# Expert-weight streaming without parked prefetch, plus rescheduled routing sums, PE filler matmuls and load order

A Trainium2 kernel in raw Bass, reviewed for correctness before it was run.

## The reference

~~~python
import jax, jax.numpy as jnp
from jax import lax
import numpy as np
D_MODEL = 1024
BATCH = 1
SEQ = 256
DEPTH = 1
DEC_BATCH = 8
DEC_SEQ = 4
PAST_LEN = 2048
PAGE_SIZE = 128
CHUNK = 128
A_GROUPS = 8
A_WIDTH = D_MODEL
A_GROUP_DIM = A_WIDTH // A_GROUPS
CONV_CH = D_MODEL
CONV_WIDTH = 31
N_EXPERTS = 32
TOP_K = 4
D_EXPERT = D_MODEL
SWIGLU_LIMIT = 7.0
SWIGLU_ALPHA = 1.702
EXPERT_BLOCK = 128
EPS = 1e-5
PROJ_COLS = 2 * A_WIDTH + 2 * CONV_CH + 2 * D_MODEL
kernel_name = "gated_chunk_gmlp_conformer_moe_step"
def rmsnorm(x, g):
    xf = x.astype(jnp.float32)
    y = xf * lax.rsqrt(jnp.mean(xf * xf, axis=-1, keepdims=True) + EPS)
    return (y * g.astype(jnp.float32)).astype(x.dtype)
def layernorm(x, g, b):
    xf = x.astype(jnp.float32)
    mu = jnp.mean(xf, axis=-1, keepdims=True)
    var = jnp.mean(jnp.square(xf - mu), axis=-1, keepdims=True)
    y = (xf - mu) * lax.rsqrt(var + EPS)
    return (y * g.astype(jnp.float32) + b.astype(jnp.float32)).astype(x.dtype)
def chunk_spatial_mix(v, w_s, b_s):
    bsz, t, _ = v.shape
    t_pad = -(-t // CHUNK) * CHUNK
    vp = jnp.pad(v, ((0, 0), (0, t_pad - t), (0, 0)))
    vp = vp.reshape(bsz, t_pad // CHUNK, CHUNK, A_GROUPS, A_GROUP_DIM)
    mask = jnp.tril(jnp.ones((CHUNK, CHUNK), dtype=bool))
    w = jnp.where(mask[None], w_s, jnp.zeros((), w_s.dtype)).astype(v.dtype)
    s = jnp.einsum('gij,bcjgd->bcigd', w, vp) + b_s.T.astype(v.dtype)[None, None, :, :, None]
    return s.reshape(bsz, t_pad, A_WIDTH)[:, :t]
def token_mixers(h, conv_buf, w_in, ln_v_g, ln_v_b, w_spatial, b_spatial, w_branch_a,
                 conv_w, conv_b, ln_conv_g, ln_conv_b, w_branch_b, b_branch_b,
                 b_gate_a, b_gate_b, w_out):
    p = jnp.einsum('btd,dk->btk', h, w_in)
    c0 = A_WIDTH
    c1 = 2 * A_WIDTH
    c2 = c1 + CONV_CH
    c3 = c2 + CONV_CH
    c4 = c3 + D_MODEL
    u_a, v_a, c_val, c_gate, g_a, g_b = jnp.split(p, [c0, c1, c2, c3, c4], axis=-1)
    u_a = jax.nn.gelu(u_a, approximate=False)
    v_a = layernorm(jax.nn.gelu(v_a, approximate=False), ln_v_g, ln_v_b)
    y_a = jnp.einsum('btk,kd->btd', u_a * chunk_spatial_mix(v_a, w_spatial, b_spatial), w_branch_a)
    glu = c_val * jax.nn.sigmoid(c_gate)
    padded = jnp.concatenate([conv_buf.astype(glu.dtype), glu], axis=1)
    conv = lax.conv_general_dilated(
        padded, conv_w[:, None, :].astype(padded.dtype), window_strides=(1,), padding='VALID',
        dimension_numbers=('NWC', 'WIO', 'NWC'), feature_group_count=CONV_CH) + conv_b
    y_b = jnp.einsum('btc,cd->btd', jax.nn.silu(layernorm(conv, ln_conv_g, ln_conv_b)), w_branch_b) + b_branch_b
    merged = jax.nn.sigmoid(g_a + b_gate_a) * y_a + jax.nn.sigmoid(g_b + b_gate_b) * y_b
    new_buf = padded[:, -(CONV_WIDTH - 1):]
    return jnp.einsum('btd,de->bte', merged, w_out), new_buf, v_a
def moe(h, w_router, b_router, w_up, b_up, w_down, b_down):
    bsz, t, d = h.shape
    n_tok = bsz * t
    x2 = h.reshape(n_tok, d)
    logits = jnp.einsum('td,de->te', x2.astype(jnp.float32), w_router.astype(jnp.float32)) + b_router.astype(jnp.float32)
    top_vals, top_idx = lax.top_k(logits, TOP_K)
    gates = jax.nn.softmax(top_vals, axis=-1)
    n_assign = n_tok * TOP_K
    flat_e = top_idx.reshape(-1).astype(jnp.int32)
    flat_tok = jnp.repeat(jnp.arange(n_tok, dtype=jnp.int32), TOP_K)
    flat_g = gates.reshape(-1)
    order = jnp.argsort(flat_e)
    sorted_e = flat_e[order]
    counts = jnp.bincount(flat_e, length=N_EXPERTS).astype(jnp.int32)
    start = jnp.cumsum(counts) - counts
    padded_counts = ((counts + EXPERT_BLOCK - 1) // EXPERT_BLOCK) * EXPERT_BLOCK
    padded_end = jnp.cumsum(padded_counts)
    padded_start = padded_end - padded_counts
    rank = jnp.arange(n_assign, dtype=jnp.int32) - start[sorted_e]
    dest = padded_start[sorted_e] + rank
    n_blk = -(-(n_assign + N_EXPERTS * (EXPERT_BLOCK - 1)) // EXPERT_BLOCK)
    n_rows = n_blk * EXPERT_BLOCK
    row_tok = jnp.zeros((n_rows,), jnp.int32).at[dest].set(flat_tok[order])
    row_gate = jnp.zeros((n_rows,), jnp.float32).at[dest].set(flat_g[order])
    block_expert = jnp.clip(
        jnp.searchsorted(padded_end, jnp.arange(n_blk, dtype=jnp.int32) * EXPERT_BLOCK, side='right'),
        0, N_EXPERTS - 1)
    xs = x2[row_tok].reshape(n_blk, EXPERT_BLOCK, d)
    def expert_block(args):
        xb, e = args
        gu = xb @ w_up[e] + b_up[e]
        gate, up = gu[:, :D_EXPERT], gu[:, D_EXPERT:]
        gate = jnp.minimum(gate, SWIGLU_LIMIT)
        up = jnp.clip(up, -SWIGLU_LIMIT, SWIGLU_LIMIT)
        act = (up + 1.0) * (gate * jax.nn.sigmoid(SWIGLU_ALPHA * gate))
        return act @ w_down[e] + b_down[e]
    out = lax.map(expert_block, (xs, block_expert)).reshape(n_rows, d)
    y = jax.ops.segment_sum(out * row_gate[:, None].astype(out.dtype), row_tok, num_segments=n_tok)
    return y.reshape(bsz, t, d).astype(h.dtype)
def layer(x, conv_buf, norm_mix_g, w_in, ln_v_g, ln_v_b, w_spatial, b_spatial, w_branch_a,
          conv_w, conv_b, ln_conv_g, ln_conv_b, w_branch_b, b_branch_b, b_gate_a, b_gate_b,
          w_out, norm_ffn_g, w_router, b_router, w_up, b_up, w_down, b_down):
    mix, new_buf, v_rows = token_mixers(
        rmsnorm(x, norm_mix_g), conv_buf, w_in, ln_v_g, ln_v_b, w_spatial, b_spatial, w_branch_a,
        conv_w, conv_b, ln_conv_g, ln_conv_b, w_branch_b, b_branch_b, b_gate_a, b_gate_b, w_out)
    x = x + mix
    x = x + moe(rmsnorm(x, norm_ffn_g), w_router, b_router, w_up, b_up, w_down, b_down)
    return x, new_buf, v_rows
def setup_inputs(seed: int = 0) -> dict:
    key = jax.random.key(seed)
    ks = iter(jax.random.split(key, 40))
    def nrm(shape, scale):
        return jax.random.normal(next(ks), shape, jnp.float32) * scale
    L, D, E, F = DEPTH, D_MODEL, N_EXPERTS, D_EXPERT
    return {
        "x_prompt": nrm((BATCH, SEQ, D), 1.0),
        "x_sample": nrm((DEC_BATCH, DEC_SEQ, D), 1.0),
        "cache_conv": nrm((L, DEC_BATCH, CONV_WIDTH - 1, CONV_CH), 0.5),
        "norm_mix_g": 1.0 + nrm((L, D), 0.02),
        "w_in": nrm((L, D, PROJ_COLS), D ** -0.5),
        "ln_v_g": 1.0 + nrm((L, A_WIDTH), 0.02),
        "ln_v_b": nrm((L, A_WIDTH), 0.02),
        "w_spatial": nrm((L, A_GROUPS, CHUNK, CHUNK), CHUNK ** -0.5),
        "b_spatial": 1.0 + nrm((L, A_GROUPS, CHUNK), 0.02),
        "w_branch_a": nrm((L, A_WIDTH, D), A_WIDTH ** -0.5),
        "conv_w": nrm((L, CONV_WIDTH, CONV_CH), CONV_WIDTH ** -0.5),
        "conv_b": nrm((L, CONV_CH), 0.02),
        "ln_conv_g": 1.0 + nrm((L, CONV_CH), 0.02),
        "ln_conv_b": nrm((L, CONV_CH), 0.02),
        "w_branch_b": nrm((L, CONV_CH, D), CONV_CH ** -0.5),
        "b_branch_b": nrm((L, D), 0.02),
        "b_gate_a": nrm((L, D), 0.02),
        "b_gate_b": nrm((L, D), 0.02),
        "w_out": nrm((L, D, D), D ** -0.5),
        "norm_ffn_g": 1.0 + nrm((L, D), 0.02),
        "w_router": nrm((L, D, E), D ** -0.5),
        "b_router": nrm((L, E), 0.01),
        "w_up": nrm((L, E, D, 2 * F), D ** -0.5),
        "b_up": nrm((L, E, 2 * F), 0.02),
        "w_down": nrm((L, E, F, D), F ** -0.5),
        "b_down": nrm((L, E, D), 0.02),
        "norm_final_g": 1.0 + nrm((D,), 0.02),
    }
def reference(x_prompt, x_sample, cache_conv, norm_mix_g, w_in, ln_v_g, ln_v_b, w_spatial,
              b_spatial, w_branch_a, conv_w, conv_b, ln_conv_g, ln_conv_b, w_branch_b,
              b_branch_b, b_gate_a, b_gate_b, w_out, norm_ffn_g, w_router, b_router, w_up,
              b_up, w_down, b_down, norm_final_g):
    xp, xs = x_prompt, x_sample
    conv_p, conv_s, v_s = [], [], []
    for l in range(DEPTH):
        lp = (norm_mix_g[l], w_in[l], ln_v_g[l], ln_v_b[l], w_spatial[l], b_spatial[l],
              w_branch_a[l], conv_w[l], conv_b[l], ln_conv_g[l], ln_conv_b[l], w_branch_b[l],
              b_branch_b[l], b_gate_a[l], b_gate_b[l], w_out[l], norm_ffn_g[l], w_router[l],
              b_router[l], w_up[l], b_up[l], w_down[l], b_down[l])
        buf0 = jnp.zeros((xp.shape[0], CONV_WIDTH - 1, CONV_CH), xp.dtype)
        xp, bp, _ = layer(xp, buf0, *lp)
        xs, bs, vs = layer(xs, cache_conv[l], *lp)
        conv_p.append(bp)
        conv_s.append(bs)
        v_s.append(vs)
    y_prompt = rmsnorm(xp, norm_final_g)
    y_sample = rmsnorm(xs, norm_final_g)
    conv_state_prompt = jnp.stack(conv_p)
    conv_state_sample = jnp.stack(conv_s)
    chunk_v_sample = jnp.stack(v_s)
    return (y_prompt, y_sample, conv_state_prompt, conv_state_sample, chunk_v_sample)
_drawn_inputs = setup_inputs
def setup_inputs(seed=0):
    import zlib
    import numpy as np
    out = dict(_drawn_inputs(seed))
    spreads = {}
    factors = {'b_gate_a': 3.257, 'b_up': 5.465, 'b_down': 6.231, 'norm_final_g': 2.784}
    for name, (base, spread) in spreads.items():
        noise = np.random.default_rng([zlib.crc32(name.encode()), seed]).standard_normal(out[name].shape)
        drawn = base * np.exp(spread * noise) if base else spread * noise
        out[name] = __import__('jax').numpy.asarray(drawn.astype(out[name].dtype))
    for name, factor in factors.items():
        out[name] = (out[name] * factor).astype(out[name].dtype)
    return out
~~~

## The kernel before

This version passed the check below.

Parts that the change does not touch are left out, as marked.

~~~python
import concourse.bass as bass
from concourse import mybir
from contextlib import ExitStack
F32 = mybir.dt.float32
I32 = mybir.dt.int32
ALU = mybir.AluOpType
ACT = mybir.ActivationFunctionType
AX = mybir.AxisListType
P = 128
D = 1024
KC = D // P
SEQ = 256
DB, DS = 8, 4
NS = DB * DS
T = SEQ + NS
NT = 3
ROWS = [P, P, NS]
W = 31
HIST = W - 1
SEG = HIST + DS
CB = HIST + SEQ + DB * SEG
G = 8
NE = 32
TOPK = 4
BLK = NE
QN = P // BLK
MAX_ROUNDS = -(-T // BLK)
MAX_ITEMS = NE + (T * TOPK) // BLK
COLUMN_MAX = MAX_ROUNDS * NE * NE - 1
FIXED = 2
SPREAD = 19
ROUND_BITS = 15 * NE
SLOTS = 12
SLOT = 2048
UP_SLOTS = 8
DOWN_SLOTS = SLOTS - UP_SLOTS
PARKED = 6
MIX_BLOCKS = 36
FILLS = MIX_BLOCKS // SLOTS
EPS = 1e-5
LIMIT = 7.0
ALPHA = 1.702
ABSENT = 4096.0
SENTINEL = 3.0e38
def token_slices(tt):
    return slice(tt * P, tt * P + ROWS[tt])
# ... lines 47 to 61 left out
def hybrid_layer(nc, a, out):
    with ExitStack() as ctx:
        def sb(name, shape, dt=F32):
            return ctx.enter_context(nc.sbuf_tensor(name, shape, dt))
        def sem(name):
            return ctx.enter_context(nc.semaphore(name))
# ... lines 68 to 84 left out
        WT = sb("WT", [P, G, P])
        WS = sb("WS", [NS, G, NS])
# ... lines 87 to 148 left out
        want8 = carve("prod", NT * 8).rearrange("p (t e) -> p t e", t=NT)
        mask = carve("prod", NT * NE).rearrange("p (t e) -> p t e", t=NT)
        gates = carve("prod", NT * NE).rearrange("p (t e) -> p t e", t=NT)
        rankm = carve("prod", NT * NE).rearrange("p (t e) -> p t e", t=NT)
        need = carve("prod", MAX_ROUNDS - 1, NE)
        key_row, less = (carve("prod", NE, NE) for _ in range(2))
        placed = carve("prod", 2 * NE, NE)
        key_col, rank, place, blocks = (carve("prod", 1, NE) for _ in range(4))
        ends, started, begins = (carve("prod", NE) for _ in range(3))
        item_place, item_expert, item_begin, item_column = (carve("prod", 1) for _ in range(4))
        parked = (big[:, 0:SLOT], big[:, SLOT:2 * SLOT], R1[:, 0:SLOT], R2[:, 0:SLOT], R4[:, 0:SLOT], R3[:, 0:SLOT])
        fing = spb[:].rearrange("p g i -> p (g i)")
        fingq = R3[:, SLOT:SLOT + 256]
        stageq = stage[:, 2, 0:256]
        banks = ctx.enter_context(nc.psum_tensor("banks", [P, 8, 512], F32))
        bank = [banks[:, i, :] for i in range(8)]
        UP, TB, XB, DN = bank[0:4]
        low, high = banks[:, 0:4, :], banks[:, 4:8, :]
        row_out = (high[:, :, 0:256], high[:, :, 256:512])
        tail_out = (high[:, :, 0:256], low[:, :, 0:256])
        Y0 = bank[4]
        slot_full = [sem(f"slot_full{k}") for k in range(SLOTS)]
        released = sem("released")
        parked_full = [sem(f"parked_full{k}") for k in range(PARKED)]
        vec_in, cw_in, cache_in, wsp_in, bup_in, lnv_in, wr_in = (
            sem(n) for n in ("vec_in", "cw_in", "cache_in", "wsp_in", "bup_in", "lnv_in", "wr_in"))
        x_in = [sem(f"x_in{tt}") for tt in range(NT)]
        xq_in = sem("xq_in")
        bdown_in, fing_in = sem("bdown_in"), sem("fing_in")
        stored, v_stored, st_stored = sem("stored"), sem("v_stored"), sem("st_stored")
        old_rows_stored = sem("old_rows_stored")
        up_used, down_used = sem("up_used"), sem("down_used")
        const_step, const_ready = sem("const_step"), sem("const_ready")
        pads_zero, history_zero = sem("pads_zero"), sem("history_zero")
# ... lines 183 to 224 left out
        NORM_MIX, GATE_A, GATE_B, B_B, CONV_B, LNC_G, LNC_B, NORM_FFN = range(8)
# ... lines 226 to 245 left out
        dev_inv = prod[:].rearrange("p b t k -> p (b t k)")[:, 0:T]
        def root(dst, src, scale, done=rooted):
            nc.scalar.activation(dst, src, ACT.Sqrt, bias=eps_col[0:src.shape[0], :], scale=scale
                                 ).then_inc(done, 1)
# ... lines 250 to 274 left out
        def _(sp):
            def load(dst, src, done):
                sp.dma_start(dst, src).then_inc(done, 16)
            def load_block(n):
                if n >= SLOTS:
                    sp.wait_ge(*mix_block_used(n - SLOTS))
                load(ring[:, n % SLOTS, :].rearrange("p (k n) -> p k n", k=KC if n < 32 else 2),
                     mix_block_source(n, a["w_in"], a["w_branch_a"], a["w_branch_b"], a["w_out"]),
                     slot_full[n % SLOTS])
            for tt in range(2):
                load(xt[:, tt, :], a["x_prompt"][0, tt * P:(tt + 1) * P, :], x_in[tt])
            load(xs_rows, a["x_sample"].rearrange("b t d -> (b t) d"), x_in[2])
            for v, name in enumerate(vec_names[4:8]):
                load(vecrows[(4 + v) * KC:(5 + v) * KC, :], a[name][0].rearrange("(c p) -> c p", p=P), vec_in)
            for n in range(4):
                load_block(n)
            cache = a["cache_conv"][0].rearrange("b h c -> (b h) c")
            for h in range(2):
                load(cache_rows[:, h, :], cache[h * 4 * HIST:(h + 1) * 4 * HIST, :], cache_in)
            load(cw_rows, a["conv_w"][0], cw_in)
            load(bup_rows, a["b_up"][0], bup_in)
            load(wsp, a["w_spatial"][0].rearrange("g i j -> i g j"), wsp_in)
            for n in range(4, 8):
                load_block(n)
            load(lnv_g, a["ln_v_g"].to_broadcast([P, D]), lnv_in)
            load(lnv_b, a["ln_v_b"].to_broadcast([P, D]), lnv_in)
            load(wr[:], a["w_router"][0].rearrange("(k p) e -> p k e", p=P), wr_in)
            load(br[:], a["b_router"].to_broadcast([P, NE]), wr_in)
            for n in range(8, SLOTS):
                load_block(n)
            for q in range(QN):
                load(xq[q * NS:(q + 1) * NS, :], a["x_sample"].rearrange("b t d -> (b t) d")[:, q * 256:(q + 1) * 256],
# ... lines 307 to 312 left out
            def load_slot(e, k):
                if k < UP_SLOTS:
                    src = a["w_up"][0, bass.ds(e, 1), k * P:(k + 1) * P, :].rearrange("e p n -> (e p) n")
                    dst = ring[:, k, :]
                else:
                    j = k - UP_SLOTS
                    src = a["w_down"][0, bass.ds(e, 1), j * 256:(j + 1) * 256, :].rearrange(
                        "e (p h) n -> p (e h n)", p=P)
                    dst = ring[:, k, :]
                sp.dma_start(dst, src).then_inc(slot_full[k], 16)
            def load_parked(e, k):
                src = a["w_up"][0, bass.ds(e, 1), k * P:(k + 1) * P, :].rearrange("e p n -> (e p) n")
                sp.dma_start(parked[k], src).then_inc(parked_full[k], 16)
            def release_parked(before):
                for k in range(PARKED):
                    sp.wait_ge(up_used, before * UP_SLOTS + (k + 1))
                    sp.sem_inc(released, 1)
            def load_up_rest(e, before):
                for k in range(PARKED, UP_SLOTS):
                    sp.wait_ge(up_used, before * UP_SLOTS + (k + 1))
                    load_slot(e, k)
            def load_down(e, before):
                for j in range(DOWN_SLOTS):
                    sp.wait_ge(down_used, before * DOWN_SLOTS + (j + 1))
                    load_slot(e, UP_SLOTS + j)
            def load_parked_again(place, after, ks):
                for k in ks:
                    sp.wait_ge(slot_full[k], place * 16 + 16 * FILLS)
                    load_parked(after, k)
            for k in range(UP_SLOTS):
                sp.wait_ge(*mix_block_used(MIX_BLOCKS - SLOTS + k))
                load_slot(0, k)
            sp.wait_ge(ya_evac, 2 * KC)
            for k in range(PARKED - 1):
                load_parked(1, k)
            for k in range(UP_SLOTS, SLOTS):
                sp.wait_ge(*mix_block_used(MIX_BLOCKS - SLOTS + k))
                load_slot(0, k)
            load_parked(1, PARKED - 1)
            sp.wait_ge(before_known, 1)
            with sp.Fori(1, NE - 1) as place:
                before = sp.value_load(items_before[0:1, bass.ds(place - 1, 1)], min_val=0, max_val=MAX_ITEMS)
                here = sp.value_load(order[0:1, bass.ds(place, 1)], min_val=0, max_val=NE - 1)
                after = sp.value_load(order[0:1, bass.ds(place + 1, 1)], min_val=0, max_val=NE - 1)
                release_parked(before)
                load_up_rest(here, before)
                load_parked_again(place + 1, after, range(0, 2))
                load_down(here, before)
                load_parked_again(place + 1, after, range(2, PARKED))
            before = sp.value_load(items_before[0:1, NE - 2:NE - 1], min_val=0, max_val=MAX_ITEMS)
            here = sp.value_load(order[0:1, NE - 1:NE], min_val=0, max_val=NE - 1)
            release_parked(before)
            load_up_rest(here, before)
            load_down(here, before)
            for tt in range(NT):
                sp.wait_ge(y_ready, tt + 1)
                if tt < 2:
                    sp.dma_start(out["y_prompt"][0, tt * P:(tt + 1) * P, :], xt[:, tt, :]).then_inc(stored, 16)
                else:
                    for q in range(QN):
                        sp.dma_start(out["y_sample"].rearrange("b t d -> (b t) d")[:, q * 256:(q + 1) * 256],
                                     xq[q * NS:(q + 1) * NS, :]).then_inc(stored, 16)
            sp.wait_ge(stored, 16 * (2 + QN))
# ... lines 376 to 379 left out
        def _(pool):
            nc.gpsimd.memset(cprompt[:, :, 0:HIST], 0.0).then_inc(history_zero, 1)
            nc.gpsimd.memset(ident[:], 0.0).then_inc(const_step, 1)
            nc.gpsimd.memset(ones[:], 1.0).then_inc(const_step, 1)
            nc.gpsimd.memset(below[:], 1.0).then_inc(const_step, 1)
            nc.gpsimd.memset(mean_w[:], 1.0 / D).then_inc(const_step, 1)
            nc.gpsimd.memset(bmask[:], 1.0).then_inc(const_step, 1)
            nc.gpsimd.memset(eps_col[:], EPS).then_inc(const_ready, 1)
            nc.gpsimd.iota(slot_ids[:], [[1, MAX_ROUNDS * BLK + BLK]], base=0, channel_multiplier=0,
                           allow_small_or_imprecise_dtypes=True).then_inc(const_step, 1)
            nc.gpsimd.iota(item_ids[:], [[0, 1]], base=0, channel_multiplier=1,
                           allow_small_or_imprecise_dtypes=True).then_inc(const_step, 1)
            nc.gpsimd.iota(key_bias[:], [[1, NE]], base=0, channel_multiplier=0,
                           allow_small_or_imprecise_dtypes=True).then_inc(order_step, 1)
            nc.gpsimd.memset(movable[:], 1.0).then_inc(order_step, 1)
            nc.gpsimd.memset(first_place[:], float(FIXED)).then_inc(order_step, 1)
            pool.wait_ge(const_step, 7)
            nc.gpsimd.affine_select(out=ident[:], in_=ident[:], compare_op=ALU.not_equal, fill=1.0, base=0,
                                    pattern=[[-1, P]], channel_multiplier=1).then_inc(const_ready, 1)
            nc.gpsimd.affine_select(out=below[:], in_=below[:], compare_op=ALU.is_gt, fill=0.0, base=0,
                                    pattern=[[1, P]], channel_multiplier=-1).then_inc(const_ready, 1)
            nc.gpsimd.affine_select(out=bmask[:], in_=bmask[:], compare_op=ALU.is_ge, fill=0.0, base=0,
                                    pattern=[[-DS, DB]], channel_multiplier=1).then_inc(const_step, 1)
            pool.wait_ge(const_step, 8)
            nc.gpsimd.affine_select(out=bmask[:], in_=bmask[:], compare_op=ALU.is_ge, fill=0.0, base=DS - 1,
                                    pattern=[[DS, DB]], channel_multiplier=-1).then_inc(const_ready, 1)
            pool.wait_ge(order_step, 3)
            nc.gpsimd.memset(key_bias[:, 0:FIXED], SENTINEL).then_inc(order_const, 1)
            nc.gpsimd.memset(movable[0:FIXED, :], 0.0).then_inc(order_const, 1)
            nc.gpsimd.tensor_copy(first_place[0:FIXED, :], item_ids[0:FIXED, :]).then_inc(order_const, 1)
            for r in range(NE - FIXED):
                p = (SPREAD * r + NE - FIXED - 1) % (NE - FIXED)
                ins = nc.gpsimd.memset(rank_at[:, p:p + 1], float(r))
            ins.then_inc(order_const, 1)
            pool.wait_ge(glu_ready, KC)
            nc.gpsimd.tensor_copy(glu_tail[:].rearrange("p c (b t) -> p c b t", b=DB),
                                  csample[:, :, :, HIST:SEG]).then_inc(tail_packed, 1)
            for_rows = a["cache_conv"][0, :, DS:HIST, :]
            pool.dma_start(out["conv_state_sample"][0, :, 0:HIST - DS, :], for_rows
                           ).then_inc(old_rows_stored, 16)
            pool.wait_ge(small_copied, 3)
            nc.gpsimd.affine_select(out=WT[:], in_=WT[:], compare_op=ALU.is_ge, fill=0.0, base=0,
                                    pattern=[[0, G], [1, P]], channel_multiplier=-1).then_inc(wt_masked, 1)
            pool.wait_ge(wr_in, 32)
            pool.wait_ge(evac_early, 1)
            nc.gpsimd.tensor_tensor(wr[:], wr[:], cols[:, NORM_FFN, :].unsqueeze(2).to_broadcast([P, KC, NE]), ALU.mult
                                    ).then_inc(wr_scaled, 1)
            for c in range(KC):
                if c >= 1:
                    pool.wait_ge(prod_used, c)
                for t in range(DS):
                    nc.gpsimd.tensor_tensor(prod[:, :, t, :], csample[:, c, :, t:t + W],
                                            convw[:, c:c + 1, :].to_broadcast([P, DB, W]), ALU.mult
                                            ).then_inc(prod_ready, 1)
            for e in range(1, NE):
                for k in range(PARKED):
                    pool.wait_ge(parked_full[k], 16 * e)
                    pool.wait_ge(released, (e - 1) * PARKED + k + 1)
                    for h in range(4):
                        ins = nc.gpsimd.tensor_copy(ring[:, k, h * 512:(h + 1) * 512], parked[k][:, h * 512:(h + 1) * 512])
                    ins.then_inc(slot_full[k], 16)
        @block.scalar
        def _(act):
            for v, name in enumerate(vec_names[0:4]):
                act.dma_start(vecrows[v * KC:(v + 1) * KC, :], a[name][0].rearrange("(c p) -> c p", p=P)
                              ).then_inc(vec_in, 16)
            act.wait_ge(pads_zero, 1)
            nc.scalar.activation(ss[:, 15:16], ss[:, 14:15], ACT.Sqrt)
            act.wait_ge(const_ready, 4)
            for tt in range(NT):
# ... lines 450 to 465 left out
            for n in range(4 * KC):
# ... lines 467 to 469 left out
                if kind == 0:
                    if c < 2:
                        act.wait_ge(glu_ready, KC - 1 + c)
                    else:
                        act.wait_ge(v_transposed, c - 1)
                    nc.scalar.activation(tmpc[:, c % 2, :], src, ACT.Gelu).then_inc(act_evac, 1)
                    if c >= 1:
                        copy_v(act, c - 1)
                elif kind == 1:
                    if c == 0:
                        copy_v(act, KC - 1)
                    if c == 0:
                        act.wait_ge(small_copied, 3)
                    nc.scalar.activation(uT[:, c, :], src, ACT.Gelu).then_inc(act_evac, 1)
                    if c == 0:
                        for h in range(2):
# ... lines 486 to 491 left out
                                           ).then_inc(st_ready, 1)
                        act.wait_ge(st_ready, 4)
                        act.dma_start(out["conv_state_prompt"][0, 0], st_rows[0:HIST, 0, :]).then_inc(st_stored, 16)
                        for b in range(DB):
                            act.dma_start(out["conv_state_sample"][0, b, HIST - DS:HIST, :],
                                          st_rows[b * DS:(b + 1) * DS, 1, :]).then_inc(st_stored, 16)
                elif kind == 2:
                    if c == 0:
                        act.wait_ge(st_stored, 16 * (1 + DB))
                    if c == 2:
                        act.wait_ge(v_stats, 1)
                        root(ss[:, 8:10], mv[:, 0:2, 1], 1.0)
                        root(ss[0:NS, 10:11], mv[0:NS, 2, 1:2], 1.0)
                    nc.scalar.activation(gaT[:, c, :], src, ACT.Sigmoid, bias=col(GATE_A, c)).then_inc(act_evac, 1)
                else:
                    if c == 0:
                        act.wait_ge(v_normed, NT)
                        act.wait_ge(centered, 1)
                        nc.scalar.activation(sq, conv, ACT.Square).then_inc(sq_ready, 1)
                    if c == 4:
                        act.wait_ge(var_ready, 1)
                        root(dev_inv, bank[5][:, 0:T], 1.0)
                    nc.scalar.activation(gbT[:, c, :], src, ACT.Sigmoid, bias=col(GATE_B, c)).then_inc(act_evac, 1)
            act.wait_ge(v_normed, NT)
            act.dma_start(out["chunk_v_sample"].rearrange("l b t d -> (l b t) d"), stage[0:NS, 2, :]
# ... lines 517 to 526 left out
            def square_rows(tt):
# ... lines 528 to 531 left out
                root(ss[:, 4 + tt:5 + tt], ss[:, tt:tt + 1], 1.0 / D, rooted2)
            act.wait_ge(ya_evac, 2 * KC)
            for q in range(QN):
                act.dma_start(out_sb[q * BLK:(q + 1) * BLK, :], a["b_down"][0, :, q * 256:(q + 1) * 256]
# ... lines 536 to 560 left out
            def take_raw(i):
                act.wait_ge(up_used, i * UP_SLOTS + UP_SLOTS)
                nc.scalar.copy(raw, UP[:, :]).then_inc(raw_ready, 1)
            def finish(i):
# ... lines 565 to 567 left out
                act.wait_ge(combT_turned, i + 1)
                nc.scalar.copy(combT, TB[:, 0:T]).then_inc(combT_ready, 1)
                act.wait_ge(down_used, i * DOWN_SLOTS + DOWN_SLOTS)
                nc.scalar.copy(out_sb, DN[:, 0:256]).then_inc(out_ready, 1)
            take_rows(0)
            act.wait_ge(gT_ready, 1)
            nc.scalar.copy(combT, TB[:, 0:T]).then_inc(combT_ready, 1)
            act.wait_ge(items_known, 1)
            bodies = act.value_load(n_bodies[0:1, 0:1], min_val=NE - 1, max_val=MAX_ITEMS - 1)
# ... lines 577 to 595 left out
        def _(dve):
            link = make_link(dve, dve_step)
            V = nc.vector
            V.memset(ss[:], 1.0).then_inc(pads_zero, 1)
            dve.wait_ge(const_ready, 4)
            V.tensor_copy(rep4[:], ident[0:DS, 0:DS].unsqueeze(1).to_broadcast([DS, DB, DS])
                          ).then_inc(ws_raw, 1)
            V.tensor_copy(below_q[:], below[0:NS, 0:NS].unsqueeze(1).to_broadcast([NS, QN, NS])).then_inc(row_mask, 1)
            V.tensor_reduce(same_row[:, 0, :], ident[:].rearrange("p (q t) -> p t q", q=QN), AX.X, ALU.add
                            ).then_inc(row_mask, 1)
            dve.wait_ge(row_mask, 2)
            V.tensor_copy(same_row[:, 1:QN, :], same_row[:, 0:1, :].to_broadcast([P, QN - 1, NS])).then_inc(row_mask, 1)
            for tt in range(NT):
                if tt == 2:
# ... lines 610 to 663 left out
            def convolve(pair, taps):
                for k in taps:
                    for c in pair:
# ... lines 667 to 670 left out
                        else:
                            dve.wait_ge(dve_step, link.count[0] - 1)
                            ins = V.scalar_tensor_tensor(acc, cprompt[:, c, k:k + SEQ], convw[:, c, k:k + 1], acc,
                                                         ALU.mult, ALU.add)
# ... lines 675 to 700 left out
            dve.wait_ge(conv_done, KC)
            dve.wait_ge(dve_step, link.count[0])
            V.tensor_reduce(tmpc[:, 0, :], conv.rearrange("p c t -> p t c"), AX.X, ALU.add).then_inc(conv_summed, 1)
            for tt in range(NT):
# ... lines 705 to 732 left out
            link(V.reciprocal(dev_inv, dev_inv))
            V.tensor_tensor(conv, conv, dev_inv.unsqueeze(1).to_broadcast([P, KC, T]), ALU.mult).then_inc(conv_normed, 1)
            for g in range(G):
                dve.wait_ge(sp_ready, g + 1)
# ... lines 737 to 741 left out
                V.tensor_tensor(sp[:, SEQ:T].rearrange("p (b i) -> p b i", b=DB),
                                b[:, SEQ:T].rearrange("p (b i) -> p b i", b=DB),
                                spb[:, g:g + 1, 0:DS].to_broadcast([P, DB, DS]), ALU.add).then_inc(sp_evac, 1)
                dve.wait_ge(sp_evac, 2 * g + 1)
                V.tensor_tensor(uT[:, g, :], uT[:, g, :], sp, ALU.mult).then_inc(sp_evac, 1)
# ... lines 747 to 750 left out
            for c in range(KC):
                dve.wait_ge(ya_ready, c + 1)
                V.tensor_tensor(gaT[:, c, :], bank[c % 4][:, 0:T], gaT[:, c, :], ALU.mult).then_inc(ya_evac, 1)
                dve.wait_ge(ya_evac, 2 * c + 1)
                V.tensor_tensor(gaT[:, c, :], gaT[:, c, :], gbT[:, c, :], ALU.add).then_inc(ya_evac, 1)
            link(V.memset(lx[:, :, NE:NE + 8], SENTINEL))
            link(V.memset(want8[:, :, TOPK:8], SENTINEL))
# ... lines 758 to 799 left out
            route(1)
            keep_rows(2)
            route(2)
            dve.wait_ge(rank_ready, 1)
            link(V.tensor_tensor(rankm[:, 0:2, :], rankm[:, 0:2, :], bank[7][:, 0:2 * NE].rearrange("p (t e) -> p t e", t=2),
                                 ALU.add))
            select_first(0)
            select_first(1)
            dve.wait_ge(rank_ready, 2)
            link(V.tensor_copy(rankm[:, 2, :], bank[5][:, NE:2 * NE]))
            select_first(2)
            V.tensor_tensor(gates[:], lx[:, :, 0:NE], top8[:, :, 0:1].to_broadcast([P, NT, NE]), ALU.subtract
                            ).then_inc(shifted, 1)
            dve.wait_ge(counted, 1)
            dve.wait_ge(order_const, 4)
            counts, count = DN[0:NE, 0:NE], DN[0:NE, NE:NE + 1]
            V.scalar_tensor_tensor(key_row, counts, float(NE), key_bias[:], ALU.mult, ALU.add)
            link(V.scalar_tensor_tensor(key_col, count, float(NE), item_ids[0:NE, :], ALU.mult, ALU.add))
            V.tensor_scalar(need, slot_ids[0:NE, BLK:MAX_ROUNDS * BLK:BLK], count, None, ALU.is_lt)
            link(V.tensor_scalar(less, key_row, key_col, None, ALU.is_lt))
            V.tensor_reduce(blocks, need, AX.X, ALU.add)
            link(V.tensor_reduce(rank, less, AX.X, ALU.add))
            link(V.scalar_tensor_tensor(less[:, 0:NE - FIXED], rank_at[:], rank, slot_ids[0:NE, 0:NE - FIXED],
                                        ALU.is_equal, ALU.mult))
            link(V.tensor_reduce(place, less[:, 0:NE - FIXED], AX.X, ALU.add))
            link(V.tensor_scalar(place, place, movable[:], first_place[:], ALU.mult, ALU.add))
            V.tensor_scalar(placed[:, 0:NE], slot_ids[0:NE, 0:NE], place, blocks, ALU.is_ge, ALU.mult)
            V.tensor_scalar(placed[:, NE:2 * NE], slot_ids[0:NE, 0:NE], place, item_ids[0:NE, :], ALU.is_equal, ALU.mult
                            ).then_inc(expert_placed, 1)
# ... lines 829 to 832 left out
            V.tensor_scalar(n_bodies[:], ends[0:1, NE - 1:NE], 1.0, None, ALU.subtract)
            V.tensor_scalar(items_before[:], ends[0:1, :], 1.0, None, ALU.subtract).then_inc(before_known, 1)
            take_x(0)
            link(V.tensor_scalar(started, ends, item_ids[:, 0:1], None, ALU.is_le))
# ... lines 837 to 852 left out
            dve.wait_ge(list_turned, 1)
            V.tensor_copy(items[:], DN[0:1, 0:P]).then_inc(items_known, 1)
            dve.wait_ge(gates_kept, 1)
            for tt in range(NT):
# ... lines 857 to 866 left out
            def activate(i, column):
                dve.wait_ge(raw_turned, i + 1)
                bias = bupT[:, bass.ds(column // NE & (NE - 1), 1), :].rearrange("p e f -> p (e f)")
                V.tensor_tensor(lin.rearrange("p (f t) -> p f t", f=16), TB[:, :].rearrange("p (f t) -> p f t", f=16),
                                bias.unsqueeze(2).to_broadcast([P, 16, BLK]), ALU.add).then_inc(biased, 1)
                dve.wait_ge(biased, i + 1)
                V.tensor_scalar(lin3[:, :, 0:64], lin3[:, :, 0:64], LIMIT, None, ALU.min).then_inc(g1_ready, 1)
# ... lines 874 to 917 left out
        def _(pe):
            mm = nc.tensor.matmul
            def tr(dst, src):
                n = src.shape[0]
                return nc.tensor.transpose(dst, src, ident[0:n, 0:n])
# ... lines 923 to 930 left out
                pe.wait_ge(xs_ready, tt + 1)
                for c in range(KC):
                    if tt == 1 and c == KC - 1:
                        pe.wait_ge(evac_early, 1)
                    ins = tr(bank[c][:, tt * P:tt * P + r], stage[0:r, tt, c * P:(c + 1) * P])
                    if tt == 2:
                        ins.then_inc(x_transposed, 1)
            def keep_busy(n):
                for _ in range(n):
                    mm(TB[:, 0:NE], ones[:], below[:, 0:NE], start=True, stop=True)
            def sum_quarters(dst):
                mm(dst, same_row[:].rearrange("p q t -> p (q t)"), ss[:, 2:3], start=True, stop=True
                   ).then_inc(quarters_summed, 1)
            def gather():
                for tt in range(2):
                    gather_prompt(tt)
                gather_sample()
            def gather_prompt(tt):
                for q in range(QN):
                    mm(XB[q * BLK:(q + 1) * BLK, 0:256], sel[:, tt, :], stage[:, tt, q * 256:(q + 1) * 256],
                       start=tt == 0, stop=False)
            def gather_sample():
                for q in range(QN):
# ... lines 954 to 968 left out
            def combine_sample(dst):
# ... lines 970 to 972 left out
                ins.then_inc(combined, 1)
            def project(n, h, dst, src):
                w = ring[:, n % SLOTS, :].rearrange("p (k n) -> p k n", k=KC)
                if h == 0:
                    pe.wait_ge(slot_full[n % SLOTS], 16 * (n // SLOTS + 1))
                for k in range(KC):
                    if n == 0 and h == 0:
# ... lines 980 to 1020 left out
            for n in range(4 * KC):
# ... lines 1022 to 1027 left out
                if n == KC:
                    pe.wait_ge(tail_packed, 1)
                    for q in range(2):
                        for c2 in range(KC):
# ... lines 1032 to 1034 left out
                            src = cprompt[:, c2, SEQ:SEQ + HIST] if q == 0 else glu_tail[:, c2, :]
                            nc.tensor.transpose(dst, src, ident[:]).then_inc(st_transposed, 1)
                if n == 2 * KC + 4:
                    pe.wait_ge(conv_summed, 1)
                    pe.wait_ge(v_rows, 2 * KC)
                    mm(bank[4][:, 0:T], mean_w[:], tmpc[:, 0, :], start=True, stop=True).then_inc(mean_ready, 1)
                    pe.wait_ge(wt_masked, 1)
                    pe.wait_ge(ws_raw, 1)
                    pe.wait_ge(st_ready, 4)
                    mm(bank[6][0:NS, 0:G * DS].rearrange("p (g i) -> p g i", g=G), rep4[:].rearrange("p b j -> p (b j)"),
                       WT[0:DS, :, 0:DS], start=True, stop=True).then_inc(ws_ready, 1)
                if n == 3 * KC + 2:
                    pe.wait_ge(conv_summed, 2)
                    mm(bank[5][:, 0:T], mean_w[:], tmpc[:, 1, :], start=True, stop=True).then_inc(var_ready, 1)
            pe.wait_ge(v_normed, NT)
            pe.wait_ge(ws_raw, 2)
# ... lines 1051 to 1067 left out
            for m in range(KC):
# ... lines 1069 to 1072 left out
                else:
                    pe.wait_ge(ya_evac, 2 * (m - 4) + 1)
                project(28 + m // 2, m % 2, bank[m % 4], uT).then_inc(ya_ready, 1)
            def wout(k):
                return ring[:, SLOTS - KC // 2 + k // 2, (k % 2) * D:(k % 2 + 1) * D]
            def mix_rows(tt, h):
                for k in range(KC):
                    if tt == 0 and h == 0:
                        pe.wait_ge(ya_evac, 2 * k + 2)
                        if k % 2 == 0:
                            pe.wait_ge(slot_full[SLOTS - KC // 2 + k // 2], 16 * FILLS)
                    ins = mm(bank[4 + 2 * tt + h][:, :], gaT[:, k, token_slices(tt)], wout(k)[:, h * 512:(h + 1) * 512],
                             start=k == 0, stop=k == KC - 1)
                ins.then_inc(mo_ready, 1)
            def mix_sample(ks):
                for k in ks:
                    for q in range(QN):
# ... lines 1090 to 1116 left out
            mix_sample(range(5, KC)).then_inc(mo_ready, 1)
            pe.wait_ge(h2T_ready, 4)
            logits(1)
            pe.wait_ge(x2_ready, 5)
            for h in range(2):
                ins = tr(bank[3][:, h * P:(h + 1) * P], xq[:, h * P:(h + 1) * P])
            ins.then_inc(x2_transposed, 1)
            pe.wait_ge(quarters_squared, 1)
            sum_quarters(bank[0][:, 256:257])
            keep_busy(3)
            pe.wait_ge(h2T_ready, 5)
            for k in range(KC):
                ins = mm(bank[5][0:NS, 0:NE], hT[:, k, SEQ:T], wr[:, k, :],
                         start=k == 0, stop=k == KC - 1)
            ins.then_inc(logits_ready, 1)
            keep_busy(3)
            pe.wait_ge(routed, 2)
            mm(bank[7][:, 0:NE], below[:], mask[:, 0, :], start=True, stop=True)
            mm(bank[7][:, NE:2 * NE], ones[:], mask[:, 0, :], start=True, stop=False)
            mm(bank[7][:, NE:2 * NE], below[:], mask[:, 1, :], start=False, stop=True).then_inc(rank_ready, 1)
            keep_busy(2)
            pe.wait_ge(routed, 3)
            for t2 in range(2):
                mm(bank[5][:, NE:2 * NE], ones[:], mask[:, t2, :], start=t2 == 0, stop=False)
            mm(bank[5][:, NE:2 * NE], below_q[:].rearrange("p q t -> p (q t)"), mask[0:NS, 2, :], start=False, stop=False)
            mm(bank[5][:, NE:2 * NE], same_row[0:NS].rearrange("p q t -> p (q t)"), rankm[0:NS, 2, :],
               start=False, stop=True).then_inc(rank_ready, 1)
            for t2 in range(2):
                mm(DN[:, 0:NE], ones[:], mask[:, t2, :], start=t2 == 0, stop=False)
            mm(DN[:, 0:NE], ones[0:NS, :], mask[0:NS, 2, :], start=False, stop=True)
            for t2 in range(2):
                mm(DN[0:NE, NE:NE + 1], mask[:, t2, :], ones[:, 0:1], start=t2 == 0, stop=False)
            mm(DN[0:NE, NE:NE + 1], mask[0:NS, 2, :], ones[0:NS, 0:1], start=False, stop=True).then_inc(counted, 1)
            for tt in range(2):
                pe.wait_ge(first_selected, tt + 1)
                pe.wait_ge(rows_kept, tt + 1)
                gather_prompt(tt)
            pe.wait_ge(first_selected, 3)
            pe.wait_ge(rows_kept, 3)
            gather_sample()
            pe.wait_ge(expert_placed, 1)
            mm(bank[6][:, 0:2 * NE], ones[0:NE, :], placed, start=True, stop=True).then_inc(order_summed, 1)
            keep_busy(3)
            turn_rows(0)
            keep_busy(3)
            def up(k, fills):
                pe.wait_ge(slot_full[k], fills)
                for g in range(4):
                    ins = mm(UP[g * BLK:(g + 1) * BLK, :], xT[:, k, :], ring[:, k, g * 512:(g + 1) * 512],
                             start=k == 0, stop=k == UP_SLOTS - 1)
                ins.then_inc(up_used, 1)
            def down(j, fills):
                pe.wait_ge(slot_full[UP_SLOTS + j], fills)
                for h in range(2):
                    f = 2 * j + h
# ... lines 1172 to 1194 left out
            for k in range(UP_SLOTS):
                up(k, 16 * (FILLS + 1))
                if k == 3:
                    pe.wait_ge(listed, 1)
                    tr(DN[0:1, 0:P], item_column).then_inc(list_turned, 1)
                if k == 5:
                    pe.wait_ge(gates_kept, 1)
# ... lines 1202 to 1255 left out
INPUTS = ["x_prompt", "x_sample", "cache_conv", "norm_mix_g", "w_in", "ln_v_g", "ln_v_b", "w_spatial", "b_spatial",
# ... lines 1257 to 1259 left out
OUTPUTS = {"y_prompt": (1, SEQ, D), "y_sample": (DB, DS, D), "conv_state_prompt": (1, 1, HIST, D),
           "conv_state_sample": (1, DB, HIST, D), "chunk_v_sample": (1, DB, DS, D)}
def kernel(**inputs):
# ... lines 1263 to 1267 left out
    for name in INPUTS:
        x = np.ascontiguousarray(inputs[name])
        arrays[f"in_{name}"] = x
        a[name] = nc.dram_tensor(f"in_{name}", x.shape, F32, kind="ExternalInput").ap()
    for name, shape in OUTPUTS.items():
        out[name] = nc.dram_tensor(f"out_{name}", shape, F32, kind="ExternalOutput").ap()
# ... lines 1274 to 1277 left out
~~~

## The change

The change removes the staging of the next expert's first six `w_up` blocks and their GpSimd copies into the ring. SP now loads all twelve ring slots directly as PE releases them, in one loop over places 1 to 31. The routing counts and sample ranks for the two prompt tiles are started before the sample rows are routed, using bank 4 and one column of `DN`, so that less work remains after the last mask. The filler matmuls become wider and fewer, two load groups are reordered, and the v-norm square roots move two columns later on ScalarE.

~~~diff
--- before.py
+++ after.py
@@ -33,9 +33,8 @@
 SLOTS = 12
 SLOT = 2048
 UP_SLOTS = 8
 DOWN_SLOTS = SLOTS - UP_SLOTS
-PARKED = 6
 MIX_BLOCKS = 36
 FILLS = MIX_BLOCKS // SLOTS
 EPS = 1e-5
 LIMIT = 7.0
@@ -155,9 +154,8 @@
         placed = carve("prod", 2 * NE, NE)
         key_col, rank, place, blocks = (carve("prod", 1, NE) for _ in range(4))
         ends, started, begins = (carve("prod", NE) for _ in range(3))
         item_place, item_expert, item_begin, item_column = (carve("prod", 1) for _ in range(4))
-        parked = (big[:, 0:SLOT], big[:, SLOT:2 * SLOT], R1[:, 0:SLOT], R2[:, 0:SLOT], R4[:, 0:SLOT], R3[:, 0:SLOT])
         fing = spb[:].rearrange("p g i -> p (g i)")
         fingq = R3[:, SLOT:SLOT + 256]
         stageq = stage[:, 2, 0:256]
         banks = ctx.enter_context(nc.psum_tensor("banks", [P, 8, 512], F32))
@@ -167,10 +165,8 @@
         row_out = (high[:, :, 0:256], high[:, :, 256:512])
         tail_out = (high[:, :, 0:256], low[:, :, 0:256])
         Y0 = bank[4]
         slot_full = [sem(f"slot_full{k}") for k in range(SLOTS)]
-        released = sem("released")
-        parked_full = [sem(f"parked_full{k}") for k in range(PARKED)]
         vec_in, cw_in, cache_in, wsp_in, bup_in, lnv_in, wr_in = (
             sem(n) for n in ("vec_in", "cw_in", "cache_in", "wsp_in", "bup_in", "lnv_in", "wr_in"))
         x_in = [sem(f"x_in{tt}") for tt in range(NT)]
         xq_in = sem("xq_in")
@@ -285,17 +281,17 @@
                 load(xt[:, tt, :], a["x_prompt"][0, tt * P:(tt + 1) * P, :], x_in[tt])
             load(xs_rows, a["x_sample"].rearrange("b t d -> (b t) d"), x_in[2])
             for v, name in enumerate(vec_names[4:8]):
                 load(vecrows[(4 + v) * KC:(5 + v) * KC, :], a[name][0].rearrange("(c p) -> c p", p=P), vec_in)
-            for n in range(4):
+            for n in range(2):
                 load_block(n)
             cache = a["cache_conv"][0].rearrange("b h c -> (b h) c")
             for h in range(2):
                 load(cache_rows[:, h, :], cache[h * 4 * HIST:(h + 1) * 4 * HIST, :], cache_in)
             load(cw_rows, a["conv_w"][0], cw_in)
             load(bup_rows, a["b_up"][0], bup_in)
             load(wsp, a["w_spatial"][0].rearrange("g i j -> i g j"), wsp_in)
-            for n in range(4, 8):
+            for n in range(2, 8):
                 load_block(n)
             load(lnv_g, a["ln_v_g"].to_broadcast([P, D]), lnv_in)
             load(lnv_b, a["ln_v_b"].to_broadcast([P, D]), lnv_in)
             load(wr[:], a["w_router"][0].rearrange("(k p) e -> p k e", p=P), wr_in)
@@ -319,52 +315,28 @@
                     src = a["w_down"][0, bass.ds(e, 1), j * 256:(j + 1) * 256, :].rearrange(
                         "e (p h) n -> p (e h n)", p=P)
                     dst = ring[:, k, :]
                 sp.dma_start(dst, src).then_inc(slot_full[k], 16)
-            def load_parked(e, k):
-                src = a["w_up"][0, bass.ds(e, 1), k * P:(k + 1) * P, :].rearrange("e p n -> (e p) n")
-                sp.dma_start(parked[k], src).then_inc(parked_full[k], 16)
-            def release_parked(before):
-                for k in range(PARKED):
-                    sp.wait_ge(up_used, before * UP_SLOTS + (k + 1))
-                    sp.sem_inc(released, 1)
-            def load_up_rest(e, before):
-                for k in range(PARKED, UP_SLOTS):
+            def load_up(e, before):
+                for k in range(UP_SLOTS):
                     sp.wait_ge(up_used, before * UP_SLOTS + (k + 1))
                     load_slot(e, k)
             def load_down(e, before):
                 for j in range(DOWN_SLOTS):
                     sp.wait_ge(down_used, before * DOWN_SLOTS + (j + 1))
                     load_slot(e, UP_SLOTS + j)
-            def load_parked_again(place, after, ks):
-                for k in ks:
-                    sp.wait_ge(slot_full[k], place * 16 + 16 * FILLS)
-                    load_parked(after, k)
             for k in range(UP_SLOTS):
                 sp.wait_ge(*mix_block_used(MIX_BLOCKS - SLOTS + k))
                 load_slot(0, k)
-            sp.wait_ge(ya_evac, 2 * KC)
-            for k in range(PARKED - 1):
-                load_parked(1, k)
             for k in range(UP_SLOTS, SLOTS):
                 sp.wait_ge(*mix_block_used(MIX_BLOCKS - SLOTS + k))
                 load_slot(0, k)
-            load_parked(1, PARKED - 1)
             sp.wait_ge(before_known, 1)
-            with sp.Fori(1, NE - 1) as place:
+            with sp.Fori(1, NE) as place:
                 before = sp.value_load(items_before[0:1, bass.ds(place - 1, 1)], min_val=0, max_val=MAX_ITEMS)
                 here = sp.value_load(order[0:1, bass.ds(place, 1)], min_val=0, max_val=NE - 1)
-                after = sp.value_load(order[0:1, bass.ds(place + 1, 1)], min_val=0, max_val=NE - 1)
-                release_parked(before)
-                load_up_rest(here, before)
-                load_parked_again(place + 1, after, range(0, 2))
+                load_up(here, before)
                 load_down(here, before)
-                load_parked_again(place + 1, after, range(2, PARKED))
-            before = sp.value_load(items_before[0:1, NE - 2:NE - 1], min_val=0, max_val=MAX_ITEMS)
-            here = sp.value_load(order[0:1, NE - 1:NE], min_val=0, max_val=NE - 1)
-            release_parked(before)
-            load_up_rest(here, before)
-            load_down(here, before)
             for tt in range(NT):
                 sp.wait_ge(y_ready, tt + 1)
                 if tt < 2:
                     sp.dma_start(out["y_prompt"][0, tt * P:(tt + 1) * P, :], xt[:, tt, :]).then_inc(stored, 16)
@@ -430,15 +402,8 @@
                 for t in range(DS):
                     nc.gpsimd.tensor_tensor(prod[:, :, t, :], csample[:, c, :, t:t + W],
                                             convw[:, c:c + 1, :].to_broadcast([P, DB, W]), ALU.mult
                                             ).then_inc(prod_ready, 1)
-            for e in range(1, NE):
-                for k in range(PARKED):
-                    pool.wait_ge(parked_full[k], 16 * e)
-                    pool.wait_ge(released, (e - 1) * PARKED + k + 1)
-                    for h in range(4):
-                        ins = nc.gpsimd.tensor_copy(ring[:, k, h * 512:(h + 1) * 512], parked[k][:, h * 512:(h + 1) * 512])
-                    ins.then_inc(slot_full[k], 16)
         @block.scalar
         def _(act):
             for v, name in enumerate(vec_names[0:4]):
                 act.dma_start(vecrows[v * KC:(v + 1) * KC, :], a[name][0].rearrange("(c p) -> c p", p=P)
@@ -497,9 +462,9 @@
                                           st_rows[b * DS:(b + 1) * DS, 1, :]).then_inc(st_stored, 16)
                 elif kind == 2:
                     if c == 0:
                         act.wait_ge(st_stored, 16 * (1 + DB))
-                    if c == 2:
+                    if c == 4:
                         act.wait_ge(v_stats, 1)
                         root(ss[:, 8:10], mv[:, 0:2, 1], 1.0)
                         root(ss[0:NS, 10:11], mv[0:NS, 2, 1:2], 1.0)
                     nc.scalar.activation(gaT[:, c, :], src, ACT.Sigmoid, bias=col(GATE_A, c)).then_inc(act_evac, 1)
@@ -805,15 +770,15 @@
                                  ALU.add))
             select_first(0)
             select_first(1)
             dve.wait_ge(rank_ready, 2)
-            link(V.tensor_copy(rankm[:, 2, :], bank[5][:, NE:2 * NE]))
+            link(V.tensor_copy(rankm[:, 2, :], bank[4][:, NE:2 * NE]))
             select_first(2)
             V.tensor_tensor(gates[:], lx[:, :, 0:NE], top8[:, :, 0:1].to_broadcast([P, NT, NE]), ALU.subtract
                             ).then_inc(shifted, 1)
             dve.wait_ge(counted, 1)
             dve.wait_ge(order_const, 4)
-            counts, count = DN[0:NE, 0:NE], DN[0:NE, NE:NE + 1]
+            counts, count = bank[4][0:NE, 2 * NE:3 * NE], DN[0:NE, 0:1]
             V.scalar_tensor_tensor(key_row, counts, float(NE), key_bias[:], ALU.mult, ALU.add)
             link(V.scalar_tensor_tensor(key_col, count, float(NE), item_ids[0:NE, :], ALU.mult, ALU.add))
             V.tensor_scalar(need, slot_ids[0:NE, BLK:MAX_ROUNDS * BLK:BLK], count, None, ALU.is_lt)
             link(V.tensor_scalar(less, key_row, key_col, None, ALU.is_lt))
@@ -936,9 +901,9 @@
                     if tt == 2:
                         ins.then_inc(x_transposed, 1)
             def keep_busy(n):
                 for _ in range(n):
-                    mm(TB[:, 0:NE], ones[:], below[:, 0:NE], start=True, stop=True)
+                    mm(TB[:, 0:256], ones[:], slot_ids[:, 0:256], start=True, stop=True)
             def sum_quarters(dst):
                 mm(dst, same_row[:].rearrange("p q t -> p (q t)"), ss[:, 2:3], start=True, stop=True
                    ).then_inc(quarters_summed, 1)
             def gather():
@@ -1122,32 +1087,30 @@
                 ins = tr(bank[3][:, h * P:(h + 1) * P], xq[:, h * P:(h + 1) * P])
             ins.then_inc(x2_transposed, 1)
             pe.wait_ge(quarters_squared, 1)
             sum_quarters(bank[0][:, 256:257])
-            keep_busy(3)
+            keep_busy(2)
             pe.wait_ge(h2T_ready, 5)
             for k in range(KC):
                 ins = mm(bank[5][0:NS, 0:NE], hT[:, k, SEQ:T], wr[:, k, :],
                          start=k == 0, stop=k == KC - 1)
             ins.then_inc(logits_ready, 1)
-            keep_busy(3)
+            keep_busy(2)
             pe.wait_ge(routed, 2)
             mm(bank[7][:, 0:NE], below[:], mask[:, 0, :], start=True, stop=True)
             mm(bank[7][:, NE:2 * NE], ones[:], mask[:, 0, :], start=True, stop=False)
             mm(bank[7][:, NE:2 * NE], below[:], mask[:, 1, :], start=False, stop=True).then_inc(rank_ready, 1)
-            keep_busy(2)
+            for t2 in range(2):
+                mm(bank[4][:, NE:3 * NE].rearrange("p (r e) -> p r e", r=2), ones[:],
+                   mask[:, t2:t2 + 1, :].to_broadcast([P, 2, NE]), start=t2 == 0, stop=False)
+            for t2 in range(2):
+                mm(DN[0:NE, 0:1], mask[:, t2, :], ones[:, 0:1], start=t2 == 0, stop=False)
             pe.wait_ge(routed, 3)
-            for t2 in range(2):
-                mm(bank[5][:, NE:2 * NE], ones[:], mask[:, t2, :], start=t2 == 0, stop=False)
-            mm(bank[5][:, NE:2 * NE], below_q[:].rearrange("p q t -> p (q t)"), mask[0:NS, 2, :], start=False, stop=False)
-            mm(bank[5][:, NE:2 * NE], same_row[0:NS].rearrange("p q t -> p (q t)"), rankm[0:NS, 2, :],
-               start=False, stop=True).then_inc(rank_ready, 1)
-            for t2 in range(2):
-                mm(DN[:, 0:NE], ones[:], mask[:, t2, :], start=t2 == 0, stop=False)
-            mm(DN[:, 0:NE], ones[0:NS, :], mask[0:NS, 2, :], start=False, stop=True)
-            for t2 in range(2):
-                mm(DN[0:NE, NE:NE + 1], mask[:, t2, :], ones[:, 0:1], start=t2 == 0, stop=False)
-            mm(DN[0:NE, NE:NE + 1], mask[0:NS, 2, :], ones[0:NS, 0:1], start=False, stop=True).then_inc(counted, 1)
+            mm(bank[4][:, NE:2 * NE], below_q[:].rearrange("p q t -> p (q t)"), mask[0:NS, 2, :], start=False, stop=False)
+            mm(bank[4][:, NE:2 * NE], same_row[0:NS].rearrange("p q t -> p (q t)"), rankm[0:NS, 2, :],
+               start=False, stop=False)
+            mm(bank[4][:, 2 * NE:3 * NE], ones[0:NS, :], mask[0:NS, 2, :], start=False, stop=True).then_inc(rank_ready, 1)
+            mm(DN[0:NE, 0:1], mask[0:NS, 2, :], ones[0:NS, 0:1], start=False, stop=True).then_inc(counted, 1)
             for tt in range(2):
                 pe.wait_ge(first_selected, tt + 1)
                 pe.wait_ge(rows_kept, tt + 1)
                 gather_prompt(tt)
@@ -1155,11 +1118,11 @@
             pe.wait_ge(rows_kept, 3)
             gather_sample()
             pe.wait_ge(expert_placed, 1)
             mm(bank[6][:, 0:2 * NE], ones[0:NE, :], placed, start=True, stop=True).then_inc(order_summed, 1)
-            keep_busy(3)
+            keep_busy(2)
             turn_rows(0)
-            keep_busy(3)
+            keep_busy(2)
             def up(k, fills):
                 pe.wait_ge(slot_full[k], fills)
                 for g in range(4):
                     ins = mm(UP[g * BLK:(g + 1) * BLK, :], xT[:, k, :], ring[:, k, g * 512:(g + 1) * 512],
~~~

## The check

The check is the build for the chip, then a run in the instruction-level simulator with its race detector on. The run must end, and the outputs must be finite and agree with the reference within bounds. The ways it can end:

A. it passes
B. a data race: two accesses to the same memory (SBUF, PSUM or DRAM) that nothing orders, a PSUM bank conflict among them
C. a semaphore race: a wait that different increments can meet, or an increment or clear that is not ordered with a wait and can change what the wait sees
D. deadlock or hang: instructions wait on each other for ever, whether the build finds the cycle, the simulator stops, or the run times out
E. NaN or inf turns up in an output or on the way
F. wrong values: finite, but they differ from the reference by more than the check allows
G. a read of memory that was never written or still holds another tile's data, or an access out of bounds
H. the build refuses the kernel: no space, an operand or instruction that the hardware rules do not allow, or a check of the builder such as low-precision accumulation
I. the chip stops the program with an error

## The review, before the run

**Ring slots 0–5.** The writer is now only the SP DMA in `load_slot`, and the reader is PE in `up`. Reuse is ordered by `sp.wait_ge(up_used, before * UP_SLOTS + (k + 1))`, where `before` is `ends - 1` of the previous place. That value is the index of that place's last item, so the wait is met when that item has finished slot k.

Each slot gets 3 mix fills (48), the fill for place 0 (64), then +16 for each of places 1 to 31. The GpSimd copy also added 16 per place, so PE's thresholds still hold. Slots 6–11 already worked this way.

**Loop bounds.** `sp.Fori(1, NE)` gives places 1 to 31. It reads `items_before[0..30]` and `order[1..31]`, which covers the old peeled tail and stays inside both rows.

**SP order.** Place p loads its up slots before it waits on `down_used` of place p-1. PE can therefore run the next item's up before the previous down without a cycle. The removed `ya_evac` wait protected only the parked regions; slots 8–11 keep `mix_block_used`.

**Bank 4.** The new group starts after `pe.wait_ge(routed, 2)`. Its mix rows were consumed by `x2_ready` 5, which PE has already waited for. Prompt logits, if they sit there, were read before `routed` reached 2. DVE's `route(2)` reads sample logits in bank 5, so the early start in bank 4 does not collide with it.

One `start=True` matmul covers columns 32–95 on all 128 partitions. The later matmuls accumulate into 32–63 and 64–95, and no second start touches the bank. The Trainium skill's PSUM page says a start clears bits over the whole bank and quadrants, so a single start is the right form. Columns 32–63 end without their own stop, but that page reports that the stop flag has no effect on the data.

The last bank 4 write carries `rank_ready`. DVE's copy into `rankm[:, 2, :]` therefore begins after all bank 4 writes and after PE's read of `rankm[0:NS, 2, :]`. `counts` is read after `counted`, and PE waits for `expert_placed` before moving on toward item work.

**DN.** `DN[0:NE, 0:1]` is now written before `routed` 3. Bank 3 last held the transposed `xq`, and `pe.wait_ge(h2T_ready, 5)` closes that read. The next write, the `item_column` transpose, waits for `listed`, which follows the count reads on DVE.

**Shapes and sums.** Output `[P, 2, NE]` matches the rhs from `to_broadcast([P, 2, NE])`. The rank region sums ones·mask0, ones·mask1, `below_q`·mask2 and `same_row`·rankm2 as before. The counts region sums all three masks. These are small integers, exact in fp32.

**keep_busy.** `slot_ids` is 9·32+32 = 320 columns wide, so `0:256` is inside it. Its iota is the sixth `const_step`, ahead of the wait for 7 that precedes the `ident` and `below` selects, so it is ordered before PE. TB is bank 1 as before. Bank-wide hazards are unchanged, and `gT` is written only after the last filler.

**Load order.** Blocks below `SLOTS` have no wait, so moving blocks 2 and 3 cannot block SP.

**Least trusted place: ScalarE's move to `c == 4`.** ScalarE now reaches the roots only after PE's projection 20, and PE waits there for `conv_summed` 1. If DVE waited for `rooted` before that reduction, three engines would wait in a cycle. The visible order is `conv_summed`, then `for tt in range(NT)`, then mean and variance work up to `dev_inv`. That leaves the v statistics or normalisation after the reduction, with no cycle. PE's other waits at that point (`v_rows`, `wt_masked`, `ws_raw`, `st_ready`) do not need these roots. The order of `rooted` increments is unchanged, so its thresholds still hold. The exact DVE lines are not shown, so some risk stays.

Chances: A 86%, B 4%, C 1%, D 4%, E 1%, F 2%, G 1%, H 1%, I 0%.

Forecast: A

## The result

The version passed the check. It also gave the right result on a Trainium2 chip.

## Why

The run ended with no race report and correct values, and the chip agreed. The explanations below come from the printed lines. The named slips are not run.

**Ring slots 0–5.** `load_up` reuses a slot after `sp.wait_ge(up_used, before * UP_SLOTS + (k + 1))`. `items_before` is `ends - 1`, the index of the previous place's last item, so the wait is met only when PE has finished slot k for that item.

Each slot's `slot_full` gets 3·16 = 48 from the mix, 64 after place 0, then 16 for each of 31 places. Before the change, slots 0–5 received the same 16 per place from the GpSimd copy, so PE's thresholds did not need to move. A new load follows PE's use of the old one, and that use follows `pe.wait_ge(slot_full[k], fills)`, so two loads of one slot never count together.

Keeping the old bound `NE - 1` without the peeled tail would leave place 31 unloaded and PE waiting for ever. Keeping `range(PARKED, UP_SLOTS)` would starve slots 0–5.

**Bank 4.** The ranks and the counts are both open across `pe.wait_ge(routed, 3)`. The first matmul, `start=t2 == 0`, covers columns 32–95 in one instruction, and every later matmul of these two sums in bank 4 has `start=False`. The Trainium skill's page on PSUM says a start clears the written-bits of the whole bank in the quadrants written. A separate start for the counts would have made the next rank matmul overwrite its partial sum. The per-expert column, which has its own start, is in another bank: `DN[0:NE, 0:1]`.

The last bank 4 matmul carries `rank_ready`, and DVE copies from bank 4 after `dve.wait_ge(rank_ready, 2)`. Had the increment stayed on the `same_row` matmul, DVE could have read bank 4 while PE still wrote the counts there.

The old group in bank 5 started after `routed` 3. Starting it earlier there would have put PE writes in the bank that holds the sample logits `bank[5][0:NS, 0:NE]`.

**DN.** The early column follows `pe.wait_ge(h2T_ready, 5)`, after the transposed `xq` was written to `bank[3]`. The later transpose into `DN[0:1, 0:P]` waits for `listed`.

**The moved roots.** In ScalarE's order the roots now come at block 20 (2·8 + 4). In PE's loop the lines left out at loop level stand ahead of the `if n == ...` steps and none follow them, so the projection of block 20 must come before `pe.wait_ge(conv_summed, 1)`, and ScalarE can reach the roots without that wait being met. In DVE's order the `conv_summed` reduction comes first and a tile loop with lines left out follows. By this order a DVE wait on `rooted` ahead of the reduction would not by itself have closed a cycle through PE. The run ended, so there is no cycle.

On the other side, ScalarE waits for `v_normed` at block 24. Moving the roots past that wait would very probably have made ScalarE wait for normalisation that needs its own roots.

**Fillers.** `slot_ids` has 9·32 + 32 = 320 columns, so `0:256` fits. Its iota is the sixth `const_step`, before the wait for 7. The filler now overwrites columns 32–255 of `TB` as well. Correct values show that nothing still needed lay there, but the lines that would prove it are left out.

**Not settled.** The exact read of the mix rows in bank 4 before the early start, the DVE normalisation lines and the targets of `turn_rows` are not printed. Whether the change is faster is not shown.

## On a chip

A simulator pass leaves open what real PSUM bits and real engine timing do: by the PSUM skill page, bits persist from earlier kernels, and the code guards this by opening both moved groups with a start. Here the chip run gave the right result; how many executions it covered is not shown.

## The review in hindsight

The forecast was right. The deciding steps were the slot count ("3 mix fills (48), the fill for place 0 (64), then +16") and the bank 4 argument that "no second start touches the bank" and that "the last bank 4 write carries `rank_ready`". At the least trusted place the conclusion held and the visible DVE order was read correctly, but the three-engine cycle it feared does not follow: in the printed PE loop the projection of block 20 can only stand ahead of the `conv_summed` wait, so the roots do not depend on that wait.

Two steps were thinner than they read. "Bank-wide hazards are unchanged" covers collisions, since the old filler already used all partitions of bank 1. It does not cover data kept in `TB` columns 32–255, which the wider `TB[:, 0:256]` now overwrites, and one filler pair follows `turn_rows(0)`. "Its mix rows were consumed by `x2_ready` 5" was stated as fact, though the printed lines do not show which read that count stands for.

The review also looked at only one side of the moved roots. The later limit, `act.wait_ge(v_normed, NT)` at block 24, was not mentioned.

## What to carry to other kernels

When a staging path is removed, recount every increment it made on the shared semaphore and check that the direct path supplies the same number for the first, middle and last trip. When two accumulations become open together, use separate banks or separate quadrants of one bank, or check that the shared bank gets one start, issued first over every quadrant both sums use, that their columns are disjoint, and that, as here, `stop=True` stands only on the last matmul of the two sums, over the same quadrants, and put the reader's increment on the last write to the whole bank. When a step moves later on one engine, check both limits: what must already be done to reach it, and which later wait on the same engine needs its result.
